# A change to a kernel

A Trainium2 kernel in raw Bass. Each change is traced through the code before it is run; then its result is given, and at the end why.

## The inputs

From the reference program:

~~~python
D_MODEL = 1024
BATCH = 1
SEQ = 256
DEPTH = 2
DEC_BATCH = 1
DEC_SEQ = 32
PAST_LEN = 256
CHUNK = 64
Q_BLOCK = 128
N_A_LAYERS = DEPTH // 2
N_B_LAYERS = DEPTH - N_A_LAYERS
MLA_HEADS = 12
QK_NOPE_DIM = 64
QK_ROPE_DIM = 32
V_HEAD_DIM = 64
Q_LORA = 384
KV_LORA = 256
ROPE_BASE = 10000.0
DIFF_HEADS = 6
DIFF_DIM = 64
MEM_LEN = 256
MEM_HEADS = 4
MEM_DIM = 64
MEM_WIDTH = MEM_HEADS * MEM_DIM
MAIN_WIDTH = MLA_HEADS * V_HEAD_DIM
MIX_WIDTH = MAIN_WIDTH + MEM_WIDTH
A_IN = Q_LORA + KV_LORA + QK_ROPE_DIM + MEM_WIDTH
B_Q = DIFF_HEADS * 2 * DIFF_DIM
B_IN = B_Q + MEM_WIDTH
B_V = DIFF_HEADS * 2 * DIFF_DIM
NUM_BUCKETS = 32
MAX_DISTANCE = 128
N_EXPERTS = 16
N_GROUPS = 4
EXPERTS_PER_GROUP = N_EXPERTS // N_GROUPS
TOP_K = 2
D_EXPERT = 512
DN_ALPHA = (2 * DEPTH) ** 0.25
DN_BETA = (8 * DEPTH) ** -0.25
EPS = 1e-6
kernel_name = 'yoco_mla_diffattn_grouped_moe_stream_step'
~~~

The reference program's inputs, by name, type and shape:

~~~text
x_prompt: float32 [1, 256, 1024]
x_sample: float32 [1, 32, 1024]
cache_mla_ckv: float32 [1, 1, 256, 256]
cache_mla_kpe: float32 [1, 1, 256, 32]
cache_diff_k: float32 [1, 256, 6, 2, 64]
cache_diff_v: float32 [1, 256, 6, 128]
cache_mem_k: float32 [2, 1, 256, 4, 64]
cache_mem_v: float32 [2, 1, 256, 4, 64]
mem_prompt: float32 [1, 256, 1024]
w_in_a: float32 [1, 1024, 928]
q_norm_g: float32 [1, 384]
kv_norm_g: float32 [1, 256]
w_uq: float32 [1, 384, 1152]
w_ukv: float32 [1, 256, 1536]
w_in_b: float32 [1, 1024, 1024]
w_kv_shared: float32 [1024, 1536]
lambda_q1: float32 [1, 64]
lambda_k1: float32 [1, 64]
lambda_q2: float32 [1, 64]
lambda_k2: float32 [1, 64]
diff_norm_g: float32 [1, 128]
rel_bias: float32 [32, 6]
w_mem_kv: float32 [2, 1024, 512]
w_out: float32 [2, 1024, 1024]
ln1_g: float32 [2, 1024]
ln1_b: float32 [2, 1024]
ln2_g: float32 [2, 1024]
ln2_b: float32 [2, 1024]
router_w: float32 [1024, 16]
router_bias: float32 [16]
expert_w_gate: float32 [2, 16, 1024, 512]
expert_w_up: float32 [2, 16, 1024, 512]
expert_w_down: float32 [2, 16, 512, 1024]
~~~

## The kernel

This version passes the check below. Parts that the changes do not touch are left out, as marked.

~~~python
import math
from contextlib import ExitStack
import numpy as np
import concourse.bass as bass
from concourse import mybir
F32 = mybir.dt.float32
I32 = mybir.dt.int32
BF16 = mybir.dt.bfloat16
U32 = mybir.dt.uint32
ALU = mybir.AluOpType
ACT = mybir.ActivationFunctionType
AX = mybir.AxisListType
D = 1024
SEQ, DEC, PAST, MEM = 256, 32, 256, 256
NT = SEQ + DEC
NK = SEQ + PAST + DEC
DEPTH = 2
CHUNK = 64
P = 128
KC = D // P
AH, NOPE, ROPE, VD = 12, 64, 32, 64
QKD = NOPE + ROPE
QL, KVL = 384, 256
BH, BD = 6, 64
BQ = BH * 2 * BD
MH, MD = 4, 64
# ... lines 27 to 30 left out
NE, NG, EPG, FE = 16, 4, 4, 512
CAP = 64
PASSES = -(-NT // CAP)
PACK = 2 * NT
# ... lines 35 to 42 left out
SAMPLE_KEY = SEQ
NSK = PAST + DEC
BIAS_D0 = SEQ + DEC - 1
BIAS_W = BIAS_D0 + P
# ... lines 47 to 53 stand in the diff
CONST_W = _at
def shape_constants():
    c = np.zeros((P, CONST_W), np.float32)
    def put(name, rows, value):
        a, n = CONST[name]
        c[rows, a:a + n] = value
    put("ident", slice(None), np.eye(P))
    put("ones", slice(None), 1.0)
    put("tri", slice(None), np.triu(np.ones((P, P)), 1))
    half = ROPE // 2
    inv = np.power(np.float32(10000.0), -np.arange(half, dtype=np.float32) / np.float32(half)).astype(np.float32)
# ... lines 65 to 77 stand in the diff
    put("cost", slice(None), ct.transpose(1, 0, 2).reshape(P, -1))
    put("sint", slice(None), st.transpose(1, 0, 2).reshape(P, -1))
    put("iota", slice(None), np.arange(XGW))
# ... lines 81 to 87 left out
def encoder_step(nc, ins, outs):
    ctx = ExitStack()
    with ctx:
        def sem(name):
            return ctx.enter_context(nc.semaphore(name))
        ARENA = 52900
        arena = ctx.enter_context(nc.sbuf_tensor("arena", [P, ARENA], F32))
        class Region:
            def __init__(self, start, end=ARENA):
                self.at, self.end = start, end
            def cut(self, *dims):
                n = int(np.prod(dims))
                v = arena[:, self.at:self.at + n]
                self.at += n
                assert self.at <= self.end, (self.at, self.end)
                if len(dims) == 2:
                    v = v.rearrange("p (a b) -> p a b", a=dims[0])
                elif len(dims) == 3:
                    v = v.rearrange("p (a b c) -> p a b c", a=dims[0], b=dims[1])
                return v
# ... lines 108 to 110 left out
        x_tok = base.cut(3, D)
        x_feat = base.cut(KC, NT)
        const = base.cut(CONST_W)
        router_w = base.cut(KC, NE)
        router_b = base.cut(NE)
        g_q = base.cut(QL // P)
        g_kv = base.cut(KVL)
        g_diff = base.cut(2 * BD)
        eps_col = base.cut(1)
        lam_rows = base.cut(4, BD)
# ... lines 121 to 133 left out
        def cst(name, rows=slice(0, P)):
            a, n = CONST[name]
            return const[rows, a:a + n]
        ident, ones, tri = cst("ident"), cst("ones"), cst("tri")
        Z = base.at
        za = Region(Z)
        mix = za.cut(3, D)
        v_all = za.cut(5, MAIN)
        zk = za.at
        mem_in = Region(Z + 3 * D).cut(2, D)
        k_feat = za.cut(2, 4, NK)
        q_feat = za.cut(4, NT)
        ckv_at = za.at
        ckv_feat = za.cut(2, NK)
        cq_feat = za.cut(3, NT)
        qm_feat = za.cut(2, NT)
        prob_both = za.cut(4 * 512)
        prob = prob_both[:, 0:1024].rearrange("p (a b) -> p a b", a=2)
        prob_t = prob_both[:, 1024:2048].rearrange("p (a b) -> p a b", a=2)
# ... lines 153 to 159 stand in the diff
        smem_k0 = Region(Z + 2048).cut(2, MW)
        ckv_raw = Region(zk).cut(3, KVL + ROPE)
        ckv_new = Region(zk + 864).cut(3, KVL + ROPE)
        ckv_past = Region(zk + 1728).cut(2, KVL + ROPE)
        cq_sq = Region(zk + 2304).cut(3, NT)
        cq_rstd = Region(zk + 3168).cut(NT)
        rope_t = Region(zk + 3456).cut(2, 3, 16)
        kv_sq = Region(zk + 3552).cut(KVL)
        kd_feat = zb.cut(BH, NK)
        qd_feat = zb.cut(BH, NT)
        qm1_feat = zb.cut(2, NT)
        bias_p = zb.cut(BH, 384)
# ... lines 172 to 176 left out
        smem_v1 = zb.cut(2, MW)
        k_new = Region(Z).cut(3, BQ)
        k_past = prob1[:, :, :, :].rearrange("p a b c -> p (a b c)").rearrange("p (a b) -> p a b", a=2)
# ... lines 180 to 186 stand in the diff
        gu_one = zm.cut(2 * SLOT).rearrange("p (u k f) -> p u k f", u=2, k=KC)
        back = Region(gu_one_at).cut(2, 3, D)
        part_at = zm.at
# ... lines 190 to 233 left out
        x_in = sem("x_in"); ident_in = sem("ident_in"); const_in = sem("const_in"); small_in = sem("small_in"); mem_in_s = sem("mem_in")
        cache_in = sem("cache_in"); lam_in = sem("lam_in"); bias_in = sem("bias_in")
        bias_out = sem("bias_out"); bias_p_in = sem("bias_p_in"); diff_in = sem("diff_in"); mem1_in = sem("mem1_in")
# ... lines 237 to 240 left out
        w_in = {n: sem("w_" + n) for n in ("mem0", "mem1", "ina", "uq", "ukv", "out0", "kvs0", "kvs1", "kvs2", "inb", "out1")}
# ... lines 242 to 244 left out
        proj_ready = sem("proj_ready")
        evac = {"a": sem("evac_act"), "v": sem("evac_dve")}
        act_own = sem("act_own"); dve_own = sem("dve_own"); pool_own = sem("pool_own")
# ... lines 248 to 254 stand in the diff
        lam_sum = sem("lam_sum"); lam_exp = sem("lam_exp")
        ss_ready = sem("ss_ready"); ss_root = sem("ss_root"); mix_ready = sem("mix_ready")
        var_ready = sem("var_ready"); var_root = sem("var_root")
# ... lines 258 to 274 left out
        back_in = [sem(f"back_in{t}") for t in range(3)]
        OV = ("ov_w", "ov_xg", "ov_gu", "ov_sig", "ov_h", "ov_ht", "ov_htc", "ov_y", "ov_yc", "ov_st", "ov_dve")
        ov = [{n: sem(f"{n}_{l}") for n in OV} for l in range(DEPTH)]
# ... lines 278 to 287 stand in the diff
            ("mixt1", "avava"), ("out1", "vvvv"), ("xa1", "av"), ("outs1", "v"), ("xb1", "av"), ("xc1", "a"), ("rank1", "v"),
        ]
        job0, order = {}, ""
# ... lines 291 to 293 left out
        def emptied(n):
            return evac[order[n]], order[:n + 1].count(order[n])
# ... lines 296 to 301 left out
        def job_end(name):
            return job0[name] + len(dict(stages)[name])
# ... lines 304 to 315 left out
        w_mem = [ring[i][:, :].rearrange("p (k f) -> p k f", k=KC) for i in (0, 2)]
        mem_in1 = ring[3][:, 0:2 * D].rearrange("p (t d) -> p t d", t=2)
# ... lines 318 to 323 stand in the diff
        w_inb = [ring[i][:, :].rearrange("p (k f) -> p k f", k=4) for i in (0, 1)]
        gu = [arena[:, 2 * j * SLOT:2 * (j + 1) * SLOT].rearrange("p (u k f) -> p u k f", u=2, k=KC) for j in range(2)]
# ... lines 326 to 330 left out
        class Own:
# ... lines 332 to 338 left out
            def settle(self):
                self.eng.wait_ge(*self.last)
        @block.sync
        def _(sp):
            def load_mem(l):
                sp.dma_start(w_mem[l], ins["w_mem_kv"][l].rearrange("(p k) f -> p k f", k=KC)).then_inc(w_in[f"mem{l}"], 16)
# ... lines 345 to 350 stand in the diff
            load_mem(0)
# ... lines 352 to 359 stand in the diff
            sp.wait_ge(kv_done, 1)
            for o, c, w in (("ckv", 0, KVL), ("kpe", KVL, ROPE)):
                sp.dma_start(outs[f"new_mla_{o}_prompt"][0, 0].rearrange("(t p) f -> p t f", p=P),
                             ckv_new[:, 0:2, c:c + w]).then_inc(out_kv, 16)
                sp.dma_start(outs[f"new_mla_{o}_sample"][0, 0], ckv_new[0:DEC, 2, c:c + w]).then_inc(out_kv, 16)
            def half_loads(name, src, after):
                sp.wait_ge(proj_ready, job_end(after))
                v = src.rearrange("(p k) f -> p k f", k=KC)
                for i in range(2):
                    sp.dma_start(w_out[i], v[:, 4 * i:4 * i + 4, :]).then_inc(w_in[name], 16)
            def load_up(l, e, buffer, s):
                for u, name in enumerate(("expert_w_gate", "expert_w_up")):
                    src = ins[name][l][bass.ds(e, 1)].rearrange("o (p k) f -> (o p) k f", k=KC)
                    sp.dma_start(buffer[:, u], src).then_inc(s, 16)
            def load_down(l, e, j, s):
                src = ins["expert_w_down"][l].rearrange("e (h p c) n -> e p h c n", h=2, c=2)
                for h in range(2):
                    sp.dma_start(dn[j][:, h], src[bass.ds(e, 1), :, h].rearrange("o p c n -> (o p) c n")).then_inc(s, 16)
# ... lines 378 to 384 stand in the diff
                if l == 1:
                    sp.wait_ge(out_dk, 64)
                load_up(l, 1, gu_one, one_in)
                sp.wait_ge(proj_ready, job_end(before_gu1))
                load_up(l, 2, gu[1], gu_in[1])
                def following(i, last=False):
                    sp.wait_ge(gu_ready[0 if isinstance(i, int) and i == 1 else 1], i + 8 * l)
                    load_up(l, 2 * i + 1, gu[0], gu_in[0])
                    sp.wait_ge(y_ready[0], i + 8 * l)
                    load_down(l, 2 * i, 0, dn_in[0])
                    if not last:
                        sp.wait_ge(gu_ready[0], i + 8 * l + 1)
                        load_up(l, 2 * i + 2, gu[1], gu_in[1])
                    sp.wait_ge(y_ready[1], i + 8 * l)
                    load_down(l, 2 * i + 1, 1, dn_in[1])
                following(1)
                with sp.Fori(2, NE // 2 - 1) as i:
                    following(i)
                following(NE // 2 - 1, last=True)
                if l == 0:
                    sp.wait_ge(gu_ready[0], 8)
                    sp.dma_start(mem_in1, ins["mem_prompt"][0].rearrange("(t p) d -> p t d", p=P)).then_inc(mem_in_s, 16)
                    load_mem(1)
                sp.wait_ge(starts_ready, l + 1)
                more = sp.value_load(flag[0:1, 0:1], min_val=0, max_val=1)
                sp.wait_ge(gu_ready[1], 8 * (l + 1))
                sp.wait_ge(y_ready[0], 8 * (l + 1))
                with sp.If(more > 0):
                    load_up(l, 0, gu[0], ov[l]["ov_w"])
                    load_down(l, 0, 0, ov[l]["ov_w"])
                    with sp.Fori(1, NE) as e:
                        sp.wait_ge(ov[l]["ov_y"], (PASSES - 1) * e)
                        load_up(l, e, gu[0], ov[l]["ov_w"])
                        load_down(l, e, 0, ov[l]["ov_w"])
                    sp.wait_ge(ov[l]["ov_y"], (PASSES - 1) * NE)
            def load_kvs(c):
# ... lines 421 to 427 stand in the diff
            load_kvs(0)
            sp.wait_ge(proj_ready, job_end("memkv1"))
# ... lines 430 to 432 left out
            for i in range(2):
                sp.dma_start(w_inb[i], inb[:, 4 * i:4 * i + 4, :]).then_inc(w_in["inb"], 16)
# ... lines 435 to 437 left out
            sp.wait_ge(*emptied(job_end("memkv1") - 1))
            store_mem(1, mem_raw1[:, 0], mem_v1)
            for dst, src in ((mem_raw1[:, 1], ins["cache_mem_k"][1, 0]), (smem_v1, ins["cache_mem_v"][1, 0])):
                sp.dma_start(dst, src.rearrange("(t p) h d -> p t (h d)", p=P)).then_inc(mem1_in, 16)
            sp.wait_ge(bias_out, 16)
# ... lines 443 to 447 left out
            sp.dma_start(bias_p[:, :, 0:P], skewed(0, slice(0, BH), P, P)).then_inc(bias_p_in, 16)
# ... lines 449 to 459 left out
            for t, (a, n) in enumerate(TOKS):
                sp.wait_ge(ln_done, 9 + t + 1)
                dst = outs["y_prompt"][0, a:a + n] if t < 2 else outs["y_sample"][0]
# ... lines 463 to 473 left out
        def _(pe):
            mm, tr = nc.tensor.matmul, nc.tensor.transpose
            job = [0]
            def fill(name=None):
                n = job[0]
                if name:
                    assert job0[name] == n, (name, n, job0[name])
                if n >= RING:
                    pe.wait_ge(*emptied(n - RING))
                job[0] += 1
                return ring_bank(n)
            def to_features(name, src, ready, before):
                for t in range(3):
                    if ready is not None:
                        pe.wait_ge(ready, before + t + 1)
                    tile_to_features(name if t == 0 else None, src, t)
# ... lines 490 to 501 left out
            def attention(l):
                s0 = sum(NS[:l])
                def scores(n):
# ... lines 505 to 515 left out
                    elif kind == "ms":
                        for j in range(4):
                            r = slice(64 * (j % 2), 64 * (j % 2) + 64)
                            last = mm(b[32 * j:32 * j + 32, 0:MEM], q[r, j // 2, SEQ:NT], kt[r, 1, j // 2, :],
# ... lines 520 to 534 stand in the diff
                            a, z = SEGS[kind][qt]
                            for m in range(2):
                                last = mm(s_bank(n, m)[:, a:z], qd_feat[64 * m:64 * m + 64, h, P * qt:P * qt + P],
                                          kd_feat[64 * m:64 * m + 64, h, 0:z - a], start=True, stop=True,
                                          tile_position=(64 * m, 0))
                    elif kind == "ds":
                        for j in range(4):
                            m, hd = j % 2, 2 * h + j // 2
                            last = mm(b[32 * j:32 * j + 32, 0:NSK], qd_feat[64 * m:64 * m + 64, hd, SEQ:NT],
                                      kd_feat[64 * m:64 * m + 64, hd, SAMPLE_KEY:NK], start=True, stop=True,
                                      tile_position=(64 * m, 32 * j))
# ... lines 546 to 602 left out
                for n in range(NS[l] + O_LAG):
                    if l == 0 and n < NS[0] and n >= 5 and (n - 5) % 5 == 0:
                        keys_queries((n - 5) // 5)
                    if l == 1 and n == 5:
                        for k in range(RING):
                            pe.wait_ge(*emptied(job[0] - 1 - k))
# ... lines 609 to 614 left out
            def keys_queries(g):
                if g == 0:
                    pe.wait_ge(cq_ready, 1)
                for pair in range(2):
                    for n in range(2):
                        b = fill(f"kq{g}" if (pair, n) == (0, 0) else None)
                        for k in range(2):
                            for j in range(2):
                                h = 4 * g + 2 * pair + j
                                last = mm(b[NOPE * j:NOPE * (j + 1), 0:NK // 2], w_ukv[:, k, h * P:h * P + NOPE],
# ... lines 625 to 649 stand in the diff
                    for c in range(2):
                        b = fill(f"out{l}" if (t, c) == (0, 0) else None)
                        if (t, c) == (0, 0):
                            pe.wait_ge(*emptied(job0[f"out{l}"] - 1))
                            pe.wait_ge(*emptied(job0[f"out{l}"] - 2))
# ... lines 655 to 657 left out
                        last.then_inc(proj_ready, 1)
# ... lines 659 to 666 left out
                last.then_inc(proj_ready, 1)
# ... lines 668 to 723 left out
            def experts(l):
# ... lines 725 to 749 left out
                def down(i, j):
                    at = i + 8 * l
# ... lines 752 to 791 left out
            def memory_features(name, src):
                for t in range(2):
                    for k0 in (0, 4):
# ... lines 795 to 797 left out
                        last.then_inc(proj_ready, 1)
            def memory_kv(name, feat, w):
                for t in range(2):
                    b = fill(name if t == 0 else None)
                    for k in range(KC):
                        last = mm(b[:, :], feat[:, k, P * t:P * t + P], w[:, k, :], start=k == 0, stop=k == KC - 1)
                    last.then_inc(proj_ready, 1)
# ... lines 805 to 815 stand in the diff
            memory_kv("memkv", mem_feat_in, w_mem[0])
            pe.wait_ge(*emptied(job0["memkv"] + 1))
            pe.wait_ge(*emptied(job0["memkv"]))
            pe.wait_ge(smem_in, 32)
            for s, src in enumerate((mem_k0, smem_k0)):
                b = fill("memt0" if s == 0 else None)
                for c in range(2):
# ... lines 823 to 829 stand in the diff
            for t, (a, n) in enumerate(TOKS[:2]):
                b = fill("ckv" if t == 0 else None)
# ... lines 832 to 834 left out
                last.then_inc(proj_ready, 1)
# ... lines 836 to 841 left out
            last.then_inc(proj_ready, 1)
            for name, c0, cn in (("cq", 0, 3), ("qm", QL + KVL + ROPE, 2)):
                for c in range(cn):
                    b = fill(name if c == 0 else None)
                    for k in range(KC):
# ... lines 847 to 852 stand in the diff
                last = mm(b[:, 0:NT], ones, cq_sq[:, c, :], start=c == 0, stop=c == 2)
            last.then_inc(proj_ready, 1)
# ... lines 855 to 857 left out
            for c in range(2):
# ... lines 859 to 861 left out
                last.then_inc(proj_ready, 1)
            b = fill()
            for c in range(2):
                last = tr(b[:, DEC * c:DEC * c + DEC], ckv_new[0:DEC, 2, P * c:P * c + P], ident[0:DEC, 0:DEC])
# ... lines 866 to 877 stand in the diff
            for i, (a, n) in enumerate(KEYS[:4]):
                for c in range(2):
                    b = fill("v0" if (i, c) == (0, 0) else None)
# ... lines 881 to 884 left out
                    last.then_inc(proj_ready, 1)
            b = fill()
            for k in range(2):
                for c in range(4):
                    wv = w_ukv[:, k, :].rearrange("p (h f) -> p h f", f=P)[:, 3 * c:3 * c + 3, NOPE:P]
# ... lines 890 to 896 stand in the diff
            route(0)
            experts(0)
            pe.wait_ge(mem_in_s, 32)
            memory_features("memx1", mem_in1)
            pe.wait_ge(w_in["mem1"], 16)
            for n in range(2):
                pe.wait_ge(*emptied(job0["memx1"] + 2 + n))
            memory_kv("memkv1", mem_feat1, w_mem[1])
            for t in range(3):
# ... lines 906 to 908 left out
                for n in range(2 if t < 2 else 1):
                    pe.wait_ge(*emptied(job0[name] + n))
                for c in range(3 if t < 2 else 0):
                    b = fill(f"kvs{t}" if c == 0 else None)
                    if t == 0:
                        pe.wait_ge(w_in[f"kvs{c}"], 16)
                    for k in range(KC):
                        last = mm(b[:, :], x_feat[:, k, P * t:P * (t + 1)], w_kvs[c][:, k, :], start=k == 0, stop=k == KC - 1)
                    last.then_inc(proj_ready, 1)
# ... lines 918 to 946 left out
            pe.wait_ge(*emptied(job_end("memkv1") - 1))
            for s in range(2):
# ... lines 949 to 952 left out
                last.then_inc(proj_ready, 1)
            for n in range(job0["memt1"] - 2, job0["memt1"] + 2):
                pe.wait_ge(*emptied(n))
# ... lines 956 to 961 left out
        def _(ac):
            own = Own(ac, act_own)
            f = nc.scalar.activation
            def jobs(name):
                for k, n in mine(name, "a"):
                    ac.wait_ge(proj_ready, n + 1)
# ... lines 968 to 988 stand in the diff
                    out_of(nc.scalar.copy(d, s))
            def feat_dst(k, b):
# ... lines 991 to 1015 left out
            for k, b in jobs("cq"):
                own(nc.scalar.copy(cq_feat[:, k, :], b[:, 0:NT]))
                out_of(f(cq_sq[:, k, :], b[:, 0:NT], ACT.Square))
            for k, b in jobs("qm"):
# ... lines 1020 to 1026 stand in the diff
            ac.wait_ge(lam_sum, 1)
            own(f(lam_s[:, 2:4], lam_s[:, 0:2], ACT.Exp), lam_exp)
            def attention(l):
                s0 = sum(NS[:l])
                def exps(n):
# ... lines 1032 to 1043 left out
                    elif kind == "dp":
                        for m in range(2):
                            for i, (a, z) in enumerate(SEGS[kind]):
                                c = 2 * i + m
                                last = f(prob1[:, n % 2, m, a:z], prob1[:, n % 2, m, a:z], ACT.Exp,
                                         bias=neg_max[:, n % 3, c:c + 1], accum_out=row_sum[:, n % 3, c:c + 1])
                                if (m, i) != (1, 1):
                                    own(last)
                    else:
                        nk = MEM if kind == "ms" else NSK
                        src = p[:, 0:nk] if kind == "ds" else b[:, 0:nk]
# ... lines 1055 to 1079 left out
                for n in range(NS[l] + O_LAG):
# ... lines 1081 to 1084 left out
                    if n < NS[l]:
                        exps(n)
                    if n >= O_LAG and steps[l][n - O_LAG][0] in ("dp", "ds"):
# ... lines 1088 to 1099 stand in the diff
                ac.wait_ge(scale_ready, 3 * n + t + 1)
                own(f(x_tok[:, t, :], x_tok[:, t, :], ACT.Identity, bias=shift[:, t, :], scale=rstd[:, t, :]), normed)
            def new_kv(t):
# ... lines 1103 to 1110 left out
            def fill_xg(j, at):
                at = ac.value_load(starts[0:1, at], min_val=0, max_val=PACK)
                return nc.scalar.copy(xg[:, j], xs[:, :, bass.ds(at, CAP)])
            def experts(l):
                def turn_out(k):
                    ac.wait_ge(packed, 9 * l + k + 2)
                    nc.scalar.copy(xs[:, k, CAP:PACK], bank[5 + (k + 1) % 3][:, :]).then_inc(xs_ready, 1)
# ... lines 1118 to 1122 left out
                def store(i, j):
                    at = i + 8 * l
# ... lines 1125 to 1231 left out
        def _(ve):
            own = Own(ve, dve_own)
            V = nc.vector
            tt, ts, stt, red = V.tensor_tensor, V.tensor_scalar, V.scalar_tensor_tensor, V.tensor_reduce
            def step(ins, s=None):
                own(ins, s)
                own.settle()
            def jobs(name):
                for k, n in mine(name, "v"):
                    ve.wait_ge(proj_ready, n + 1)
                    yield k, ring_bank(n)
            def out_of(ins):
                own(ins, evac["v"])
            def copies(name, dst):
                for k, b in jobs(name):
                    d, s = dst(k, b)
                    out_of(V.tensor_copy(d, s))
            def feat_dst(k, b):
# ... lines 1250 to 1254 left out
            own(V.memset(map_coef[:, :], 1.0))
            step(V.memset(row_sum[:, :, :], 1.0), presets)
            def mem_dst(feat):
# ... lines 1258 to 1265 stand in the diff
            own(V.tensor_copy(mem_v, mem_k0[:, :, MW:2 * MW]))
            copies("memt0", lambda k, b: (mem_kt[:, k].rearrange("p c m -> p (c m)"), b[:, :]))
            ve.wait_ge(lam_in, 64)
# ... lines 1269 to 1277 stand in the diff
                own(stt(ckv_new[:, t, 0:KVL], ckv_raw[:, t, 0:KVL], row_sum[:, 1, t:t + 1], g_kv, ALU.mult, ALU.mult))
            cos = cst("cost").rearrange("p (t f) -> p t f", t=3)
            sin = cst("sint").rearrange("p (t f) -> p t f", t=3)
            k1, k2 = ckv_raw[:, :, KVL:KVL + 16], ckv_raw[:, :, KVL + 16:KVL + 32]
            own(tt(rope_t[:, 0], k1, cos, ALU.mult))
            step(tt(rope_t[:, 1], k2, sin, ALU.mult))
            step(tt(ckv_new[:, :, KVL:KVL + 16], rope_t[:, 0], rope_t[:, 1], ALU.subtract))
# ... lines 1285 to 1307 stand in the diff
                else:
                    for c in range(4):
                        own(V.tensor_copy(v_all[0:DEC, 4, 3 * VD * c:3 * VD * (c + 1)], b[DEC * c:DEC * (c + 1), 0:3 * VD]),
                            evac["v"] if c == 3 else None)
            ve.wait_ge(lam_exp, 1)
            step(tt(lam_s[:, 4:5], lam_s[:, 2:3], lam_s[:, 3:4], ALU.subtract))
            step(ts(lam_s[:, 5:6], lam_s[:, 4:5], LAM_INIT, -1.0, ALU.add, ALU.mult))
            for m in (32, 96):
# ... lines 1316 to 1330 stand in the diff
                    kind, h = steps[l][n]
                    ve.wait_ge(scores_ready, s0 + n + 1)
# ... lines 1333 to 1340 left out
                    elif kind == "dp":
                        if s0 + n >= 2:
                            ve.wait_ge(pt_ready, s0 + n - 1)
# ... lines 1344 to 1381 left out
                def outputs(n):
# ... lines 1383 to 1385 left out
                    ve.wait_ge(o_ready, s0 + n + 1)
# ... lines 1387 to 1400 left out
                if l == 0:
                    ve.wait_ge(out_mem, 32)
                for n in range(NS[l] + O_LAG):
# ... lines 1404 to 1409 stand in the diff
                    if 1 <= n <= NS[l]:
                        post(n - 1)
# ... lines 1412 to 1424 left out
            def ln_scale(n, t):
                ve.wait_ge(var_root, 3 * n + t + 1)
                step(V.reciprocal(rstd[:, t, :], rstd[:, t, :]))
                step(stt(shift[:, t, :], mean_var[:, t, 0:1], -1.0, rstd[:, t, :], ALU.mult, ALU.mult), scale_ready)
            def ln_finish(n, t):
                ve.wait_ge(ln_in, 32 * (n + 1))
# ... lines 1431 to 1512 left out
            def experts(l):
                def form(i, j):
                    ve.wait_ge(sig_ready[j], i + 8 * l + 1)
                    hidden(j, dve_moe, 6 * i + 3 * j + 48 * l, h_ready[j])
                def turned(i, j):
                    ve.wait_ge(ht_ready[j], i + 8 * l + 1)
                    hidden_t(j, ht_copied[j])
                def pair(i, last=False):
                    turned(i, 0)
                    form(i, 1)
                    turned(i, 1)
                    if not last:
                        form(i + 1, 0)
                form(0, 0)
                pair(0)
                with ve.Fori(1, NE // 2 - 1) as i:
                    pair(i)
                pair(NE // 2 - 1, last=True)
                ve.wait_ge(starts_ready, l + 1)
                more = ve.value_load(flag[0:1, 0:1], min_val=0, max_val=1)
                with ve.If(more > 0):
                    o = ov[l]
                    with ve.Fori(0, NE) as e:
                        with ve.Fori(0, PASSES - 1) as q:
                            n = (PASSES - 1) * e + q
                            ve.wait_ge(o["ov_sig"], n + 1)
                            hidden(0, o["ov_dve"], 3 * (PASSES - 1) * e + 3 * q, o["ov_h"])
                            ve.wait_ge(o["ov_ht"], n + 1)
                            hidden_t(0, o["ov_htc"])
# ... lines 1542 to 1597 left out
            for k, b in jobs("kvs"):
                for c in range(3):
                    for j in range(4):
                        at = 4 * P * c + P * j
                        dst = k_new[0:DEC, 2, at:at + P] if at < BQ else v_all[0:DEC, 4, at - BQ:at - BQ + P]
# ... lines 1603 to 1616 left out
            ve.wait_ge(out_dk, 64)
# ... lines 1618 to 1620 left out
            ve.wait_ge(ss_root, 1)
# ... lines 1622 to 1629 left out
        def _(po):
            own = Own(po, pool_own)
            G = nc.gpsimd
# ... lines 1633 to 1635 left out
            for c, w, name in ((0, KVL, "ckv"), (KVL, ROPE, "kpe")):
                po.dma_start(ckv_past[:, :, c:c + w],
# ... lines 1638 to 1648 stand in the diff
                    po.dma_start(par[:, i, :], ins[name][l].partition_broadcast(P)).then_inc(ln_in, 16)
            def layer(l):
                po.wait_ge(o_ready, sum(NS[:l + 1]))
                ln_load(ln1_par, "ln1_g", "ln1_b", l)
                for n, (t, part) in enumerate(((0, 1), (1, 1), (0, 2), (2, 1), (1, 2), (2, 2))):
# ... lines 1654 to 1656 left out
                    po.wait_ge(part_ready, 6 * l + n + 1)
# ... lines 1658 to 1665 left out
                po.wait_ge(ln_done, 6 * l + 3)
# ... lines 1667 to 1697 left out
def kernel(**inputs):
# ... lines 1699 to 1701 left out
    constants, onehot = shape_constants()
    arrays = {name: np.ascontiguousarray(inputs[name]) for name in _INS}
    arrays.update(constants=constants, bucket_onehot=onehot)
    arrays = {f"in_{name}": a for name, a in arrays.items()}
    ins = {name[3:]: nc.dram_tensor(name, a.shape, mybir.dt.from_np(a.dtype), kind="ExternalInput").ap()
           for name, a in arrays.items()}
    outs = {name: nc.dram_tensor(f"out_{name}", shape, F32, kind="ExternalOutput").ap() for name, shape in _OUTS}
# ... lines 1709 to 1711 left out
~~~

## The check

Each version is built for the chip and then run in the instruction-level simulator with its race detector on. The run must end, and the outputs must be finite and agree with the reference within bounds. A version can fail by a data race, a semaphore race, a deadlock, NaN or inf, wrong values, a read of memory that it has not written, or a refusal by the build. The simulator fills memory that was never written with NaN and refuses most reads of bytes that still belong to an earlier tile.

## Change 1, to the kernel above

~~~diff
--- before.py
+++ after.py
@@ -47,7 +47,7 @@
 BIAS_ROWS = P + 2
 CONST = {}
 _at = 0
-for _name, _n in (("ident", P), ("ones", P), ("tri", P), ("cosq", NT), ("sinq", NT), ("rot", ROPE),
+for _name, _n in (("ident", P), ("ones", P), ("tri", P), ("rotq", NT),
                   ("cost", 3 * 16), ("sint", 3 * 16), ("iota", XGW), ("rowbase", NE), ("tri4", EPG * EPG)):
     CONST[_name] = (_at, _n)
     _at += _n
@@ -65,13 +65,10 @@
     pos = np.concatenate([np.arange(SEQ), PAST + np.arange(DEC)]).astype(np.float32)
     ang = (pos[:, None] * inv[None, :]).astype(np.float32)
     cos, sin = np.cos(ang).astype(np.float32), np.sin(ang).astype(np.float32)
-    put("cosq", slice(NOPE, QKD), np.concatenate([cos.T, cos.T]))
-    put("sinq", slice(NOPE, QKD), np.concatenate([sin.T, sin.T]))
-    rot = np.zeros((ROPE, ROPE), np.float32)
-    for m in range(half):
-        rot[m + half, m] = -1.0
-        rot[m, m + half] = 1.0
-    put("rot", slice(NOPE, QKD), rot)
+    scale = np.float32(QKD ** -0.5)
+    put("rotq", slice(0, NOPE), scale)
+    put("rotq", slice(NOPE, QKD), scale * np.concatenate([cos.T, cos.T]))
+    put("rotq", slice(QKD, P), scale * np.concatenate([-sin.T, sin.T]))
     ct, st = np.zeros((3, P, half), np.float32), np.zeros((3, P, half), np.float32)
     for t, (a, n) in enumerate(TOKS):
         ct[t, :n], st[t, :n] = cos[a:a + n], sin[a:a + n]
@@ -153,7 +150,6 @@
         mem_v = za.cut(2, MW)
         mem_kt = za.cut(2, 2, MEM)
         smem_v = za.cut(2, MW)
-        rope_tmp = za.cut(NT)
         zb = Region(zk)
         mem_feat_in = prob_both.rearrange("p (k m) -> p k m", k=KC)
         mem_k0 = Region(Z).cut(2, 2 * MW)
@@ -180,7 +176,7 @@
         mem_raw1 = prob1_t[:, :, :].rearrange("p a b -> p (a b)").rearrange("p (s t w) -> p s t w", s=2, t=2)
         sq_tmp = lam_rows[:, :, :].rearrange("p a b -> p (a b)")[:, 0:P]
         head_ss = zb.cut(3, BH)
-        zt = Region(ckv_at, ckv_at + 2 * NK)
+        zt = Region(ckv_at - 4 * NT, ckv_at)
         rel_tab, onehot, bias_row = zt.cut(BH), zt.cut(BIAS_W), zt.cut(BIAS_W)
         zm = Region(Z + 3 * D)
         gu_one_at = zm.at
@@ -248,7 +244,7 @@
         kv_done = sem("kv_done")
         kpe_ready = sem("kpe_ready"); kpe_spread = sem("kpe_spread")
         cq_ready = sem("cq_ready"); kv_root = sem("kv_root")
-        q_ready = sem("q_ready")
+        wq_ready = sem("wq_ready")
         scores_ready = sem("scores_ready"); stats_ready = sem("stats_ready"); exp_done = sem("exp_done")
         probs_ready = sem("probs_ready"); pt_ready = sem("pt_ready"); pt_copied = sem("pt_copied")
         o_ready = sem("o_ready"); o_copied = sem("o_copied")
@@ -278,10 +274,10 @@
         out_mem = sem("out_mem"); out_kv = sem("out_kv"); out_dk = sem("out_dk"); out_y = sem("out_y")
         RING0, RING = 5, 3
         stages = [
-            ("memx", "av" * 2), ("bias", "v"), ("x0", "vavav"), ("memkv", "av"), ("memt0", "av"),
-            ("ckv", "aaa"), ("cq", "aaa"), ("qm", "av"), ("cqss", "a"), ("ckvt", "vav"), ("kpet", "vv"),
+            ("memx", "av" * 2), ("x0", "vavav"), ("bias", "v"), ("memkv", "av"), ("memt0", "av"),
+            ("ckv", "aaa"), ("cq", "aaa"), ("qm", "aa"), ("cqss", "a"), ("ckvt", "vav"), ("kpet", "vv"),
             ("v0", "av" * 4 + "v"),
-            ("kq0", "avavaavavavv"), ("kq1", "avavaavavavv"), ("kq2", "avavaavavavv"),
+            ("kq0", "avavvvvv"), ("kq1", "avavvvvv"), ("kq2", "avavvvvv"),
             ("mixt0", "avava"), ("out0", "vvvv"), ("xa0", "av"), ("outs0", "v"), ("xb0", "av"), ("xc0", "a"), ("rank0", "v"),
             ("memx1", "av" * 2), ("memkv1", "aa"), ("x2a", "av"), ("kvs0", "ava"), ("x2b", "av"), ("kvs1", "vav"), ("x2c", "a"),
             ("kvs", "v"), ("qd", "av" * 4), ("kt1", "vavavav"), ("memt1", "av"),
@@ -318,6 +314,7 @@
         mem_feat1 = ring[3][:, 2 * D:4 * D].rearrange("p (k m) -> p k m", k=KC)
         w_ina = [ring[2 + i][:, 0:4 * A_IN].rearrange("p (k f) -> p k f", k=4) for i in range(2)]
         w_uq = ring[4][:, 0:3 * AH * QKD].rearrange("p (k f) -> p k f", k=3)
+        w_q = arena[:, 0:3 * AH * P].rearrange("p (k h f) -> p k h f", k=3, h=AH)
         w_ukv = ring[5][:, 0:2 * AH * 128].rearrange("p (k f) -> p k f", k=2)
         w_out = [ring[2 + i][:, :].rearrange("p (k f) -> p k f", k=4) for i in range(2)]
         w_kvs = [ring[i][:, :].rearrange("p (k f) -> p k f", k=KC) for i in (5, 2, 3)]
@@ -345,6 +342,7 @@
             def store_mem(l, k, v):
                 for o, src in (("k", k), ("v", v)):
                     sp.dma_start(outs[f"new_mem_{o}_prompt"][l, 0].rearrange("(t p) h d -> p t (h d)", p=P), src).then_inc(out_mem, 16)
+            sp.dma_start(mem_in, ins["mem_prompt"][0].rearrange("(t p) d -> p t d", p=P)).then_inc(mem_in_s, 16)
             sp.dma_start(x_tok[:, 0:2, :], ins["x_prompt"][0].rearrange("(t p) d -> p t d", p=P)).then_inc(x_in, 16)
             sp.wait_ge(x_cleared, 1)
             sp.dma_start(x_tok[0:DEC, 2, :], ins["x_sample"][0]).then_inc(x_in, 16)
@@ -352,8 +350,17 @@
             ina = ins["w_in_a"][0].rearrange("(p k) f -> p k f", k=KC)
             for i in range(2):
                 sp.dma_start(w_ina[i], ina[:, 4 * i:4 * i + 4, :]).then_inc(w_in["ina"], 16)
+            sp.dma_start(const[:, P:], ins["constants"][:, P:]).then_inc(const_in, 16)
             sp.dma_start(w_ukv, ins["w_ukv"][0].rearrange("(k p) f -> p k f", p=P)).then_inc(w_in["ukv"], 16)
             sp.dma_start(w_uq, ins["w_uq"][0].rearrange("(k p) f -> p k f", p=P)).then_inc(w_in["uq"], 16)
+            sp.dma_start(router_w, ins["router_w"].rearrange("(p k) e -> p k e", k=KC)).then_inc(small_in, 16)
+            sp.dma_start(router_b, ins["router_bias"].partition_broadcast(P)).then_inc(small_in, 16)
+            with nc.allow_non_contiguous_dma(reason="384 gains onto partitions"):
+                sp.dma_start(g_q, ins["q_norm_g"][0].rearrange("(c p) -> p c", p=P)).then_inc(small_in, 16)
+            sp.dma_start(g_kv, ins["kv_norm_g"][0].partition_broadcast(P)).then_inc(small_in, 16)
+            sp.dma_start(g_diff, ins["diff_norm_g"][0].partition_broadcast(P)).then_inc(small_in, 16)
+            for i, name in enumerate(("lambda_q1", "lambda_k1", "lambda_q2", "lambda_k2")):
+                sp.dma_start(lam_rows[:, i, :], ins[name][0].partition_broadcast(P)).then_inc(lam_in, 16)
             for n in range(job0["memkv"], job0["memkv"] + 2):
                 sp.wait_ge(*emptied(n))
             store_mem(0, mem_k0[:, :, 0:MW], mem_k0[:, :, MW:2 * MW])
@@ -378,7 +385,8 @@
             def experts(l, before_gu0, before_down, before_gu1):
                 sp.wait_ge(proj_ready, job_end(before_gu0))
                 load_up(l, 0, gu[0], gu_in[0])
-                sp.wait_ge(proj_ready, job_end(before_down))
+                if before_down != before_gu0:
+                    sp.wait_ge(proj_ready, job_end(before_down))
                 load_down(l, 0, 0, dn_in[0])
                 load_down(l, 1, 1, dn_in[1])
                 sp.wait_ge(o_ready, sum(NS[:l + 1]))
@@ -421,7 +429,7 @@
                 kvs = ins["w_kv_shared"].rearrange("(p k) f -> p k f", k=KC)
                 sp.dma_start(w_kvs[c], kvs[:, :, 512 * c:512 * (c + 1)]).then_inc(w_in[f"kvs{c}"], 16)
             half_loads("out0", ins["w_out"][0], "qm")
-            experts(0, "memkv", "kq2", "outs0")
+            experts(0, "kq2", "kq2", "outs0")
             sp.wait_ge(y_ready[1], 8)
             for t in range(3):
                 sp.wait_ge(back_in[t], 32)
@@ -520,15 +528,15 @@
                                       start=True, stop=True, tile_position=(64 * (j % 2), 32 * j))
                     elif kind == "ap":
                         g, hh = (h // 4) % 2, h % 4
-                        pe.wait_ge(q_ready, h + 1)
+                        pe.wait_ge(*emptied(job0[f"kq{h // 4}"] + 4 + hh))
                         for qt in range(2):
                             a, z = SEGS[kind][qt]
-                            last = mm(b[:, a:z], q_feat[0:QKD, hh, P * qt:P * qt + P],
-                                      k_feat[0:QKD, g, hh, 0:z - a], start=True, stop=True)
+                            last = mm(b[:, a:z], q_feat[:, hh, P * qt:P * qt + P],
+                                      k_feat[:, g, hh, 0:z - a], start=True, stop=True)
                     elif kind == "as":
                         for j in range(4):
-                            last = mm(b[32 * j:32 * j + 32, 0:NSK], q_feat[0:QKD, j, SEQ:NT],
-                                      k_feat[0:QKD, h % 2, j, SAMPLE_KEY:NK], start=True, stop=True,
+                            last = mm(b[32 * j:32 * j + 32, 0:NSK], q_feat[:, j, SEQ:NT],
+                                      k_feat[:, h % 2, j, SAMPLE_KEY:NK], start=True, stop=True,
                                       tile_position=(0, 32 * j))
                     elif kind == "dp":
                         for qt in range(2):
@@ -625,25 +633,11 @@
                                           ckv_feat[:, k, n * NK // 2:(n + 1) * NK // 2],
                                           start=k == 0, stop=k == 1, tile_position=(0, NOPE * j))
                         last.then_inc(proj_ready, 1)
-                def query(hh):
-                    h = 4 * g + hh
+                for hh in range(4):
                     b = fill()
                     for k in range(3):
-                        last = mm(b[0:QKD, 0:NT], w_uq[:, k, h * QKD:(h + 1) * QKD], cq_feat[:, k, :],
-                                  start=k == 0, stop=k == 2)
+                        last = mm(b[:, 0:NT], w_q[:, k, 4 * g + hh, :], cq_feat[:, k, :], start=k == 0, stop=k == 2)
                     last.then_inc(proj_ready, 1)
-                    return job[0] - 1
-                def rotation(hh, of):
-                    pe.wait_ge(*emptied(of))
-                    b = fill()
-                    mm(b[NOPE:QKD, 0:NT], cst("rot", slice(NOPE, QKD)), q_feat[NOPE:QKD, hh, :], start=True, stop=True,
-                       tile_position=(64, 64)).then_inc(proj_ready, 1)
-                before = query(0)
-                for hh in range(1, 4):
-                    at = query(hh)
-                    rotation(hh - 1, before)
-                    before = at
-                rotation(3, before)
             def project_out(l):
                 pe.wait_ge(w_in[f"out{l}"], 32)
                 for t, (a, n) in enumerate(TOKS[:2]):
@@ -805,11 +799,11 @@
             pe.wait_ge(ident_in, 16)
             pe.wait_ge(mem_in_s, 16)
             memory_features("memx", mem_in)
+            pe.wait_ge(x_in, 32)
+            to_features("x0", x_tok, None, 0)
             pe.wait_ge(bias_in, 32)
             b = fill("bias")
             mm(b[0:BH, 0:BIAS_W], rel_tab[0:32, :], onehot[0:32, :], start=True, stop=True).then_inc(proj_ready, 1)
-            pe.wait_ge(x_in, 32)
-            to_features("x0", x_tok, None, 0)
             pe.wait_ge(w_in["mem0"], 16)
             for n in range(2):
                 pe.wait_ge(*emptied(job0["memx"] + 2 + n))
@@ -823,7 +817,6 @@
                     for t in range(2):
                         last = tr(b[:, MEM * c + P * t:MEM * c + P * t + P], src[:, t, P * c:P * c + P], ident)
                 last.then_inc(proj_ready, 1)
-            pe.wait_ge(const_in, 16)
             pe.wait_ge(w_in["ina"], 32)
             pe.wait_ge(*emptied(job0["x0"] + 4))
             pe.wait_ge(*emptied(job0["x0"] + 3))
@@ -847,6 +840,7 @@
                         last = mm(b[:, 0:NT], w_ina[k // 4][:, k % 4, c0 + P * c:c0 + P * c + P], x_feat[:, k, :],
                                   start=k == 0, stop=k == KC - 1)
                     last.then_inc(proj_ready, 1)
+            pe.wait_ge(const_in, 16)
             b = fill("cqss")
             pe.wait_ge(*emptied(job0["cq"] + 2))
             for c in range(3):
@@ -866,12 +860,15 @@
             last.then_inc(proj_ready, 1)
             b = fill("kpet")
             for i, (src, t, n) in enumerate(kv_tiles[:4]):
-                last = mm(b[NOPE:QKD, P * i:P * i + P], src[:, t, KVL:KVL + ROPE], ident, start=True, stop=True,
-                          tile_position=(0, 64))
+                for c in (NOPE, QKD):
+                    last = mm(b[c:c + ROPE, P * i:P * i + P], src[:, t, KVL:KVL + ROPE], ident, start=True, stop=True,
+                              tile_position=(0, c))
             last.then_inc(proj_ready, 1)
             b = fill()
-            mm(b[NOPE:QKD, 0:DEC], ckv_new[0:DEC, 2, KVL:KVL + ROPE], ident[0:DEC, 0:DEC], start=True, stop=True,
-               tile_position=(0, 64)).then_inc(proj_ready, 1)
+            for c in (NOPE, QKD):
+                last = mm(b[c:c + ROPE, 0:DEC], ckv_new[0:DEC, 2, KVL:KVL + ROPE], ident[0:DEC, 0:DEC], start=True,
+                          stop=True, tile_position=(0, c))
+            last.then_inc(proj_ready, 1)
             pe.wait_ge(w_in["ukv"], 16)
             pe.wait_ge(*emptied(job0["ckvt"] + 2))
             pe.wait_ge(*emptied(job0["ckvt"] + 1))
@@ -890,7 +887,7 @@
                     last = mm(b[DEC * c:DEC * (c + 1), 0:3 * VD].rearrange("p (h f) -> p h f", f=VD),
                               ckv_feat[:, k, NK - DEC:NK], wv, start=k == 0, stop=k == 1, tile_position=(0, DEC * c))
             last.then_inc(proj_ready, 1)
-            pe.wait_ge(w_in["uq"], 16)
+            pe.wait_ge(wq_ready, 3)
             attention(0)
             to_features("mixt0", mix, mix_ready, 0)
             project_out(0)
@@ -968,21 +965,11 @@
                     yield k, ring_bank(n)
             def out_of(ins):
                 own(ins, evac["a"])
-            ac.dma_start(mem_in, ins["mem_prompt"][0].rearrange("(t p) d -> p t d", p=P)).then_inc(mem_in_s, 16)
             ac.dma_start(ident, ins["constants"][:, 0:P]).then_inc(ident_in, 16)
             ac.dma_start(rel_tab[0:32, :], ins["rel_bias"]).then_inc(bias_in, 16)
             ac.dma_start(onehot[0:32, :], ins["bucket_onehot"]).then_inc(bias_in, 16)
             ac.dma_start(smem_k0, ins["cache_mem_k"][0, 0].rearrange("(t p) h d -> p t (h d)", p=P)).then_inc(smem_in, 16)
             ac.dma_start(smem_v, ins["cache_mem_v"][0, 0].rearrange("(t p) h d -> p t (h d)", p=P)).then_inc(smem_in, 16)
-            ac.dma_start(const[:, P:], ins["constants"][:, P:]).then_inc(const_in, 16)
-            ac.dma_start(router_w, ins["router_w"].rearrange("(p k) e -> p k e", k=KC)).then_inc(small_in, 16)
-            ac.dma_start(router_b, ins["router_bias"].partition_broadcast(P)).then_inc(small_in, 16)
-            with nc.allow_non_contiguous_dma(reason="384 gains onto partitions"):
-                ac.dma_start(g_q, ins["q_norm_g"][0].rearrange("(c p) -> p c", p=P)).then_inc(small_in, 16)
-            ac.dma_start(g_kv, ins["kv_norm_g"][0].partition_broadcast(P)).then_inc(small_in, 16)
-            ac.dma_start(g_diff, ins["diff_norm_g"][0].partition_broadcast(P)).then_inc(small_in, 16)
-            for i, name in enumerate(("lambda_q1", "lambda_k1", "lambda_q2", "lambda_k2")):
-                ac.dma_start(lam_rows[:, i, :], ins[name][0].partition_broadcast(P)).then_inc(lam_in, 16)
             def copies(name, dst):
                 for k, b in jobs(name):
                     d, s = dst(k, b)
@@ -1020,7 +1007,6 @@
                 out_of(nc.scalar.mul(qm_feat[:, k, :], b[:, 0:NT], MD ** -0.5))
             for k, b in jobs("cqss"):
                 out_of(f(cq_rstd, b[:, 0:NT], ACT.Sqrt, bias=eps_col, scale=1.0 / QL))
-            ac.wait_ge(bias_out, 16)
             copies("ckvt", lambda k, b: (ckv_feat[:, k, 0:512], b[:, :]))
             copies("v0", lambda k, b: (v_all[0:KEYS[k // 2][1], k // 2, 384 * (k % 2):384 * (k % 2) + 384],
                                        b[0:KEYS[k // 2][1], 0:384]))
@@ -1088,12 +1074,8 @@
                         squares(n - O_LAG)
             def keys_queries(g):
                 for k, b in jobs(f"kq{g}"):
-                    hh = {4: 0, 5: 1, 7: 2, 9: 3}.get(k)
-                    if k < 4:
-                        own(nc.scalar.copy(k_feat[0:NOPE, g % 2, k, 0:NK // 2], b[0:NOPE, 0:NK // 2]))
-                        out_of(nc.scalar.copy(k_feat[0:NOPE, g % 2, k + 1, 0:NK // 2], b[NOPE:P, 0:NK // 2]))
-                    else:
-                        out_of(nc.scalar.mul(q_feat[0:QKD, hh, :], b[0:QKD, 0:NT], QKD ** -0.5))
+                    own(nc.scalar.copy(k_feat[0:NOPE, g % 2, k, 0:NK // 2], b[0:NOPE, 0:NK // 2]))
+                    out_of(nc.scalar.copy(k_feat[0:NOPE, g % 2, k + 1, 0:NK // 2], b[NOPE:P, 0:NK // 2]))
             def normalise(n, t):
                 ac.wait_ge(var_ready, 3 * n + t + 1)
                 own(f(rstd[:, t, :], mean_var[:, t, 1:2], ACT.Sqrt, bias=eps_col, scale=1.0), var_root)
@@ -1258,8 +1240,8 @@
                 return lambda k, b: (feat[:, 4 * (k % 2):4 * (k % 2) + 4, P * (k // 2):P * (k // 2) + P],
                                      b[:, :].rearrange("p (k n) -> p k n", n=P))
             copies("memx", mem_dst(mem_feat_in))
+            copies("x0", feat_dst)
             copies("bias", lambda k, b: (bias_row[0:BH, :], b[0:BH, 0:BIAS_W]))
-            copies("x0", feat_dst)
             copies("memkv", lambda k, b: (mem_k0[:, k, :], b[:, :]))
             ve.wait_ge(evac["a"], order[:job0["memkv"] + 1].count("a"))
             own.settle()
@@ -1269,9 +1251,8 @@
             for i in range(2):
                 step(tt(lam_rows[:, 2 * i, :], lam_rows[:, 2 * i, :], lam_rows[:, 2 * i + 1, :], ALU.mult))
                 step(red(lam_s[:, i:i + 1], lam_rows[:, 2 * i, :], AX.X, ALU.add), lam_sum if i else None)
-            for k, b in jobs("qm"):
-                out_of(ts(qm_feat[:, k, :], b[:, 0:NT], MD ** -0.5, None, ALU.mult))
             ve.wait_ge(small_in, 80)
+            ve.wait_ge(const_in, 16)
             ve.wait_ge(kv_root, 1)
             step(V.reciprocal(row_sum[:, 1, 0:3], row_sum[:, 1, 0:3]))
             for t in range(3):
@@ -1285,23 +1266,22 @@
             own(tt(rope_t[:, 0], k1, sin, ALU.mult))
             step(tt(rope_t[:, 1], k2, cos, ALU.mult))
             step(tt(ckv_new[:, :, KVL + 16:KVL + 32], rope_t[:, 0], rope_t[:, 1], ALU.add), kv_done)
+            def ckvt_dst(k, b):
+                if k < 2:
+                    return ckv_feat[:, k, 0:512], b[:, :]
+                return ckv_feat[:, :, 512:NK], b[:, 0:2 * DEC].rearrange("p (c n) -> p c n", c=2)
+            copies("ckvt", ckvt_dst)
+            for k, b in jobs("kpet"):
+                if k == 0:
+                    ve.wait_ge(out_kv, 64)
+                    out_of(V.tensor_copy(k_feat[NOPE:P, 0, 0, 0:512], b[NOPE:P, :]))
+                else:
+                    out_of(V.tensor_copy(k_feat[NOPE:P, 0, 0, 512:NK], b[NOPE:P, 0:DEC]))
             ve.wait_ge(*emptied(job0["cqss"]))
             step(V.reciprocal(cq_rstd, cq_rstd))
             for c in range(3):
                 step(stt(cq_feat[:, c, :], cq_feat[:, c, :], g_q[:, c:c + 1], cq_rstd, ALU.mult, ALU.mult),
                      cq_ready if c == 2 else None)
-            def ckvt_dst(k, b):
-                if k < 2:
-                    return ckv_feat[:, k, 0:512], b[:, :]
-                return ckv_feat[:, :, 512:NK], b[:, 0:2 * DEC].rearrange("p (c n) -> p c n", c=2)
-            ve.wait_ge(bias_out, 16)
-            copies("ckvt", ckvt_dst)
-            for k, b in jobs("kpet"):
-                if k == 0:
-                    ve.wait_ge(out_kv, 64)
-                    out_of(V.tensor_copy(k_feat[NOPE:QKD, 0, 0, 0:512], b[NOPE:QKD, :]))
-                else:
-                    out_of(V.tensor_copy(k_feat[NOPE:QKD, 0, 0, 512:NK], b[NOPE:QKD, 0:DEC]))
             for k, b in jobs("v0"):
                 if k < 8:
                     out_of(V.tensor_copy(v_all[:, k // 2, 384 * (k % 2):384 * (k % 2) + 384], b[:, 0:384]))
@@ -1316,15 +1296,11 @@
                 own(V.tensor_copy(map_coef[m:m + 32, :], lam_s[m:m + 32, 5:6]))
             def keys_queries(g):
                 for k, b in jobs(f"kq{g}"):
-                    hh = {6: 0, 8: 1, 10: 2, 11: 3}.get(k)
                     if k < 4:
                         own(V.tensor_copy(k_feat[0:NOPE, g % 2, k - 1, NK // 2:NK], b[0:NOPE, 0:NK // 2]))
                         out_of(V.tensor_copy(k_feat[0:NOPE, g % 2, k, NK // 2:NK], b[NOPE:P, 0:NK // 2]))
                     else:
-                        r = slice(NOPE, QKD)
-                        own(tt(rope_tmp[r, :], b[r, 0:NT], cst("sinq", r), ALU.mult), evac["v"])
-                        step(tt(q_feat[r, hh, :], q_feat[r, hh, :], cst("cosq", r), ALU.mult))
-                        step(tt(q_feat[r, hh, :], q_feat[r, hh, :], rope_tmp[r, :], ALU.add), q_ready)
+                        out_of(tt(q_feat[:, k - 4, :], b[:, 0:NT], cst("rotq"), ALU.mult))
             def attention(l):
                 s0 = sum(NS[:l])
                 def stats(n):
@@ -1404,6 +1380,7 @@
                     if l == 0 and n < NS[0] and n >= 5 and (n - 5) % 5 == 0:
                         if n == 5:
                             ve.wait_ge(kpe_spread, 1)
+                            ve.wait_ge(bias_out, 16)
                         keys_queries((n - 5) // 5)
                     if n < NS[l]:
                         stats(n)
@@ -1638,11 +1615,19 @@
                              ins["cache_mla_" + name][0, 0].rearrange("(t p) f -> p t f", p=P)).then_inc(cache_in, 16)
             po.wait_ge(*emptied(job0["bias"]))
             po.dma_start(bias_dram, bias_row[0:BH, :].unsqueeze(1).broadcast_to([BH, BIAS_ROWS, BIAS_W])).then_inc(bias_out, 16)
+            po.wait_ge(w_in["uq"], 16)
+            po.wait_ge(proj_ready, job_end("memkv"))
+            heads = w_uq.rearrange("p k (h f) -> p k h f", h=AH)
+            half = ROPE // 2
+            for dst, src in ((slice(0, QKD), slice(0, QKD)), (slice(QKD, QKD + half), slice(NOPE + half, QKD)),
+                             (slice(QKD + half, P), slice(NOPE, NOPE + half))):
+                own(G.tensor_copy(w_q[:, :, :, dst], heads[:, :, :, src]), wq_ready)
+            own.settle()
             po.wait_ge(*emptied(job0["kpet"] + 1))
             for g in range(2):
                 for hh in range(4):
                     if (g, hh) != (0, 0):
-                        own(G.tensor_copy(k_feat[NOPE:QKD, g, hh, :], k_feat[NOPE:QKD, 0, 0, :]),
+                        own(G.tensor_copy(k_feat[NOPE:P, g, hh, :], k_feat[NOPE:P, 0, 0, :]),
                             kpe_spread if (g, hh) == (1, 3) else None)
             def ln_load(par, g, b, l):
                 for i, name in enumerate((g, b)):
~~~

### Trace

1. Hunks, in order.
- Constants: `cosq`, `sinq`, `rot` (288+288+32) become `rotq` (288). `const` and `Z` shrink by 320 columns.
- `rotq` values: rows 0-63 scale, 64-95 scale·cos, 96-127 scale·(-sin, sin).
- `rope_tmp` removed.
- `zt` moves from `ckv_at` to `ckv_at - 4 * NT`.
- `q_ready` goes, `wq_ready` comes.
- Stages: `x0` before `bias`; `qm` "aa"; `kq*` "avavvvvv".
- `w_q` = arena 0:4608.
- SP: takes `mem_in`, const and small loads from ACT.
- `experts(0, ...)` gates on `kq2` for both loads.
- PE: full 128-row q/k, direct queries, kpet into two column blocks, moved waits.
- ACT: loads and its `bias_out` wait removed, query scaling removed.
- DVE: `x0`/`bias` swapped; `ckvt` and `kpet` copies moved before the `cq_rstd` and `cq_feat` work; q evacuated by one multiply; `bias_out` wait moved to n == 5.
- Pool: builds `w_q`, and spreads rows 64-127 instead of 64-95.

2. Algebra of the rotation. `w_q` columns 96-111 take source 80-95 (x2) and 112-127 take 64-79 (x1). After `rotq` the rows are x1·cos, x2·cos, -x2·sin, x1·sin. The keys hold k1, k2, k1, k2. The dot product is k1(x1cos - x2sin) + k2(x2cos + x1sin), as the old `rot` gave. The scale is applied once, rows 0-63 included. The values agree.

3. Who owns arena 0:4608? A slot is 4096 columns (`gu` packs u=2, k=8, f=512 in 2*SLOT). `w_q` is ring[0] and the first 512 columns of ring[1]. ring[0] holds `w_mem[0]`, last read by `memkv`; Pool has `po.wait_ge(proj_ready, job_end("memkv"))`. The next writer is `load_up(l, 0, gu[0], ...)`, now after `job_end("kq2")`, the last reader of `w_q`. `w_uq` is read by Pool after `w_in["uq"]`; its overwrite also follows kq2, which follows `pe.wait_ge(wq_ready, 3)`. Three copies give exactly 3. Both buffers are ordered.

4. Does moved `zt` collide? It needs 6 + 415 + 415 = 836 columns of 1152, exactly inside `q_feat`. With zk = Z + 6912, `k_feat` is zk..zk+4352 and `q_feat` follows, so scratch up to zk+3808 stays clear. `q_feat` is first written by DVE in `keys_queries(0)` at n = 5, after `ve.wait_ge(bias_out, 16)`. Pool's DMA behind that semaphore waited on the bias evacuation, itself behind the PE read. ACT no longer writes `q_feat`, and `ckv_feat` no longer overlaps `zt`, so the removed ACT wait is not missed.

5. Job counts. kq has 8 jobs: a, v, a, v, then 4 v. PE makes 4 key fills and 4 query fills. `fill` of job 5 waits for job 2 (ACT), job 6 for job 3, job 7 for job 4. The `ap` step waits for job 4 + hh, so both k halves and q are in place. Rewriting q for g = 1 follows `proj_ready` of a matmul issued after the scores of g = 0, and matmuls complete in program order according to the Trainium skill's TensorE page. `bias` and `x0` are swapped alike on PE, DVE and in the stages; `x0` runs before `bias` on all of them. `qm` is all ACT, and the DVE loop over it is gone.

6. Are the new kpet outputs legal? The matmuls have 32 output columns at positions (0,64) and (0,96), writing PSUM rows 64-95 and 96-127, matching their start partitions. The DVE copy of rows 64-127 reads only written rows. The small loads count five times 16 = 80 and lam four times 16 = 64, as waited. `const_in` is now waited by DVE before `cos` and by PE before `ones`.

7. What does the moved kpet copy release? Pool has:
`po.wait_ge(*emptied(job0["kpet"] + 1))`
then `G.tensor_copy(k_feat[NOPE:P, g, hh, :], k_feat[NOPE:P, 0, 0, :])`.
Each (g, hh) block is 544 columns from zk + 544·(4g + hh). The scratch in the same bytes is: `ckv_new` 864-1728, `ckv_past` 1728-2304, `cq_sq` 2304-3168, `cq_rstd` 3168-3456, `rope_t` 3456-3552, `kv_sq` 3552-3808.
First trip (0,1) writes 544-1088. A middle trip (1,1) writes 2720-3264. Trip (1,2) writes 3264-3808. The last, (1,3), writes 3808-4352. So (1,1) and (1,2) together cover all of `cq_rstd` on rows 64-127.

8. Are readers of each scratch finished by then? `ckv_new` and `ckv_past` are read by PE up to kpet's second job, whose evacuation Pool awaits; the stores of `ckv_new` are behind DVE's `ve.wait_ge(out_kv, 64)` before that evacuation. `cq_sq` is read by cqss on PE, earlier still. `rope_t` is finished on DVE by the `step` calls. ACT's Sqrt write of `cq_rstd` is job cqss; `fill` of the third ckvt job waits for it, hence ordered.

9. And DVE's own use of `cq_rstd`? The new order is: the kpet loop ends with
`out_of(V.tensor_copy(k_feat[NOPE:P, 0, 0, 512:NK], b[NOPE:P, 0:DEC]))`, which increments `evac["v"]`, and only then
`ve.wait_ge(*emptied(job0["cqss"]))`, `step(V.reciprocal(cq_rstd, cq_rstd))`, and three `stt(cq_feat..., g_q..., cq_rstd, ...)`.
`cq_rstd` spans all 128 partitions. Before the change these four instructions preceded the kpet evacuation, so Pool's wait implied them. Now Pool's wait is met before the reciprocal has been issued. Pool's (1,1) write of 3168-3264 and (1,2) write of 3264-3456 face DVE's read-and-write and three reads of those bytes.

10. Can something else order them? Pool's earlier waits are `w_in["uq"]`, `proj_ready` at memkv, and `own.settle()` on its own copies; none follows the cq work. `cq_ready` is incremented by DVE's last `stt`, but only PE's `keys_queries` is shown waiting on it. DVE waits for `kpe_spread` only at n == 5, which orders later DVE work after Pool, not Pool after this work. The four short DVE operations may often finish first, since four Pool copies come before (1,1), but that is timing and not an order. The body of `Own` is left out; in the printed uses it settles on its own engine's last increment.

11. Weighing. The rotation algebra, `w_q`, `zt`, the job counts and the PSUM placement hold. The unordered pair is Pool's spread into `k_feat[64:128, 1, 1..2]` against DVE's reciprocal and scaling through `cq_rstd`. It exists on every schedule as a missing edge; corrupted values would need unlucky timing. The race detector should therefore report a data race first.

Verdict before the run: it fails with a data race (chance of passing: 5 in 100).

### Result

The version failed with a data race.

~~~text
RaceCondition: Single-core race (core 0)
WRITE(arena) without proper synchronization with prior op WRITE(arena) which is DVE instruction #31, but this WRITE is only synchronized with DVE instructions through #30.
Prior Instruction I-4011 : DVE Reciprocal wait:S[evac_act]>=15 out=[dt.float32@arena_set+42359:[[52900, 128], [1, 288]]] in=[dt.float32@arena_set+42359:[[52900, 128], [1, 288]]]  update:S[dve_own]++1
Current Instruction I-5361 :  PL TensorCopy out=[dt.float32@arena_set+3427511:[[52900, 64], [1, 544]]] in=[dt.float32@arena_set+3424791:[[52900, 64], [1, 544]]]  update:S[pool_own]++1
~~~

## Trying a fix

Step 9 found it: DVE #31 is its Reciprocal on `cq_rstd` (42359, 288 columns), #30 the last kpet copy. Pool's write at row 64, column 41911 is trip (1,1). Pool needs the last cq scaling's `cq_ready`; waiting there keeps the early kpet evacuation.

~~~diff
--- before.py
+++ after.py
@@ -1625,4 +1625,5 @@
             own.settle()
             po.wait_ge(*emptied(job0["kpet"] + 1))
+            po.wait_ge(cq_ready, 1)
             for g in range(2):
                 for hh in range(4):
~~~

`cq_ready` rises once, at the third scaling, and each `step` before it has settled, so one wait orders the reciprocal and all three reads before the spread. The wait closes no cycle: DVE reaches that scaling without needing Pool's spread, and waits for `kpe_spread` only at n == 5. No space or job count changes. The remaining risk is a second fault that this race hid, in the moved scratch, `w_q` or left-out lines. Chance of passing: 88 in 100.

The patched version passed the check.

The run confirms that the patched version passes the simulator check; it was not run on a chip. The wait cures the fault and keeps the change's early evacuation. It gives up the overlap of the spread with the cq work, more widely than needed: the first four copies, (0,1) to (1,0), touch no column of `cq_rstd`, so the wait could stand just before (1,1). Calling #30 the last kpet copy is likely only, as `Own` is left out.

## Why change 1 failed

The Trainium skill's big-picture page gives the rule: engines run independently, and only a semaphore orders them. A count raised by a compute instruction orders another engine that waits for it behind the issuing engine's compute up to that increment and behind nothing issued later. Before the change the reciprocal and the three scalings came ahead of the `kpet` copies in DVE's program, so the one evacuation count covered them as well. A chip could be harmed too, on partitions 64 to 127: a late DVE could scale `cq_feat` by key data or its reciprocal, and a late reciprocal could overwrite spread keys (not run).

The trace in hindsight. Step 9 decided it, on step 7's block arithmetic, and step 10 found no other edge. Step 8's ordering of the `Sqrt` write also fits: the `a` evacuations through `cqss` number 15, the printed wait. Steps 7 to 10 hold on what decides the case, though step 10's list of Pool's earlier waits leaves out `po.wait_ge(*emptied(job0["bias"]))`; DVE's bias copy comes before the cq work, so that wait adds no edge to that work. Step 7's list of scratch leaves out `ckv_raw` at 0-864, which (0,1) also overwrites in part; its last printed reads on DVE come before the `kpet` copies. Step 9 says too firmly that Pool's wait is met before the reciprocal has been issued: it can be met before the reciprocal has finished, which is enough for the race. Step 3 relied on the left-out definition of `ring` for its slot positions, and step 10 on the left-out body of `Own`. The patched version keeps `w_q`, `zt`, the job lists and the moved waits, and the check found no second fault in them; no run tested those hunks alone. The trace named no second fault.

To carry over. When an instruction whose count releases another engine is moved earlier, list the instructions it used to follow. Check whether any of them touches bytes that the released engine will write, or writes bytes that it will read, scratch aliases included, with no other wait to order the two.
